# A change to a kernel

A Trainium2 kernel in Tile for eight cores. Each change is traced through the code before it is run; then its result is given, and at the end why.

## The inputs

From the reference program:

~~~python
D_MODEL = 1024
BATCH = 1
SEQ = 1024
DEPTH = 1
MIX_WIDTH = D_MODEL
HG_WIDTH = MIX_WIDTH // 2
HG_HEAD_DIM = 128
HG_HEADS = HG_WIDTH // HG_HEAD_DIM
GL_WIDTH = MIX_WIDTH - HG_WIDTH
GL_HEADS = 4
GL_DV = GL_WIDTH // GL_HEADS
GL_DK = GL_DV // 2
GL_QK = GL_HEADS * GL_DK
GATE_RANK = 16
GATE_TAU = 16.0
CHUNK = 16
N_GROUPS = 8
EXPERTS_PER_GROUP = 8
N_EXPERTS = N_GROUPS * EXPERTS_PER_GROUP
TOP_K = 2
D_EXPERT = D_MODEL // 2
MOE_BLOCK = 128
DEEPNORM_ALPHA = (2.0 * DEPTH) ** 0.25
DEEPNORM_BETA = (8.0 * DEPTH) ** -0.25
LN_EPS = 1e-5
IN_SPLITS = (HG_WIDTH, HG_WIDTH, HG_WIDTH, HG_WIDTH, GL_QK, GL_QK, GL_WIDTH, GATE_RANK, GL_WIDTH)
IN_COLS = sum(IN_SPLITS)
kernel_name = 'hymba_hgrn2_gla_hmoe_deepnorm'
_drawn_inputs = setup_float32
def setup_float32(seed: int = 0) -> dict:
    key = jax.random.key(0)
    ks = jax.random.split(key, 20)
    L = DEPTH
    f32 = jnp.float32
    def nrm(k, shape, scale):
        return jax.random.normal(k, shape, f32) * scale
    col_scale = jnp.concatenate([jnp.full((n,), DEEPNORM_BETA if i in (2, 6) else 1.0, f32)
                                 for i, n in enumerate(IN_SPLITS)])
    return {
        'x': nrm(ks[0], (BATCH, SEQ, D_MODEL), 1.0),
        'w_in': nrm(ks[1], (L, D_MODEL, IN_COLS), D_MODEL ** -0.5) * col_scale,
        'w_a2': nrm(ks[2], (L, GATE_RANK, GL_QK), GATE_RANK ** -0.5),
        'b_a': nrm(ks[3], (L, GL_QK), 0.1),
        'lb_logits': nrm(ks[4], (L + 1, HG_WIDTH), 0.5),
        'norm_h': 1.0 + nrm(ks[5], (L, HG_WIDTH), 0.02),
        'norm_g': 1.0 + nrm(ks[6], (L, GL_WIDTH), 0.02),
        'w_out': nrm(ks[7], (L, MIX_WIDTH, D_MODEL), MIX_WIDTH ** -0.5 * DEEPNORM_BETA),
        'ln1_g': 1.0 + nrm(ks[8], (L, D_MODEL), 0.02),
        'ln1_b': nrm(ks[9], (L, D_MODEL), 0.02),
        'w_group_router': nrm(ks[10], (L, D_MODEL, N_GROUPS), D_MODEL ** -0.5),
        'w_expert_router': nrm(ks[11], (L, D_MODEL, N_EXPERTS), D_MODEL ** -0.5),
        'w_gate': nrm(ks[12], (L, N_EXPERTS, D_MODEL, D_EXPERT), D_MODEL ** -0.5 * DEEPNORM_BETA),
        'w_up': nrm(ks[13], (L, N_EXPERTS, D_MODEL, D_EXPERT), D_MODEL ** -0.5 * DEEPNORM_BETA),
        'w_down': nrm(ks[14], (L, N_EXPERTS, D_EXPERT, D_MODEL), D_EXPERT ** -0.5 * DEEPNORM_BETA),
        'ln2_g': 1.0 + nrm(ks[15], (L, D_MODEL), 0.02),
        'ln2_b': nrm(ks[16], (L, D_MODEL), 0.02),
    }
def setup_float32(seed=0):
    import zlib
    import numpy as np
    out = dict(_drawn_inputs(seed))
    spreads = {}
    factors = {'w_a2': 2.684,
     'b_a': 6.441,
     'norm_h': 8.0,
     'norm_g': 8.0,
     'ln1_g': 2.947,
     'ln1_b': 2.803,
     'ln2_g': 2.863,
     'ln2_b': 2.858}
    for name, (base, spread) in spreads.items():
        noise = np.random.default_rng([zlib.crc32(name.encode()), seed]).standard_normal(out[name].shape)
        drawn = base * np.exp(spread * noise) if base else spread * noise
        out[name] = __import__('jax').numpy.asarray(drawn.astype(out[name].dtype))
    for name, factor in factors.items():
        out[name] = (out[name] * factor).astype(out[name].dtype)
    return out
def setup_inputs():
    return {k: jnp.asarray(v).astype(jnp.bfloat16) for k, v in setup_float32(0).items()}
~~~

## The kernel

This version passes the check below. Parts that the changes do not touch are left out, as marked.

~~~python
import numpy as np
import concourse.bass as bass
from concourse import mybir
from concourse.replica_groups import get_dma_mask_from_physical, logical_to_physical_core_id
from concourse.libnrt import PhysicalAddress
AXES = ("core_a", "core_b", "hbm")
NC = 8
T, D = 1024, 1024
CE = 64
NB = 2
CAP = 16 * NB
ALPHA = 2.0 ** 0.25
EPS = 1e-5
NMETA = 16
ROW = D + NMETA
BF = mybir.dt.bfloat16
F32 = mybir.dt.float32
I32 = mybir.dt.int32
U32 = mybir.dt.uint32
U8 = mybir.dt.uint8
ALU = mybir.AluOpType
ACT = mybir.ActivationFunctionType
AX = mybir.AxisListType
GROUPS = [list(range(NC))]
def input_shard_spec():
    return {}
def _const_table():
    cols = {}
    parts = []
    def add(name, a):
        a = np.asarray(a, np.float32)
        cols[name] = (sum(p.shape[1] for p in parts), a.shape[1])
        parts.append(a)
# ... lines 34 to 37 left out
    add("io8", np.tile(np.arange(8), (128, 1)))
    add("io32m", np.tile(np.arange(CAP) - 256, (128, 1)))
    add("ioCm", np.tile(np.arange(CE) - 256, (128, 1)))
    add("gsub", np.tile(np.repeat(np.arange(8), 8), (128, 1)))
    return np.concatenate(parts, 1).astype(np.float32), cols
def _core_table():
    t = np.zeros((NC, 128, 8), np.float32)
    for c in range(NC):
        hg = c < 4
        t[c, :, 0] = 1.0 if hg else 0.0
        if hg:
            t[c, :, 2] = 128 ** -0.5
        else:
            t[c, :64, 1] = 1.0
            t[c, :64, 2] = 64 ** -0.5
        t[c, :, 3] = 1.0 if hg else 1.0 / 16.0
        t[c, :, 4] = 0.0 if hg else 1.0
        t[c, :, 5] = -t[c, :, 3]
        t[c, :, 6] = -t[c, :, 4]
    return t
def kernel(tc, ins, outs):
    nc = tc.nc
    ctab, cc = _const_table()
    consts = nc.inline_tensor(ctab.astype(mybir.dt.np(BF)), name="consts_bf")
    cores = nc.inline_tensor(_core_table(), name="core_scalars")
    sp = nc.sync
    V, A, G, PE = nc.vector, nc.scalar, nc.gpsimd, nc.tensor
    x2 = ins["x"][0]
    w_in = ins["w_in"][0]
    from contextlib import ExitStack
    with ExitStack() as es:
        kp = es.enter_context(tc.sbuf_pool(name="keep", bufs=1))
        wp = es.enter_context(tc.sbuf_pool(name="wts", bufs=1))
        ct = kp.tile([128, ctab.shape[1]], BF, name="ct")
        core = kp.tile([128, 8], F32, name="core")
        def C(name):
            o, n = cc[name]
            return ct[:, o:o + n]
        def core_col(i):
            return core[:, i:i + 1]
        xa = wp.tile([128, 8, 1024], BF, name="xa", tag="xa")
        w4 = wp.tile([128, 8, 512], BF, name="w4", tag="w4")
        wga = kp.tile([128, 8, 16], BF, name="wga")
        xr = x2.rearrange("(b p) d -> p b d", p=128)
        sp.dma_start(out=ct[:], in_=consts[:, :])
        sp.dma_start(out=xa[:, 0:2, :], in_=xr[:, 0:2, :])
        pid = nc.sync.partition_id()
        g = pid // 4
# ... lines 86 to 88 left out
        def off(e, lo, hi):
            return nc.s_assert_within(sp.snap(e), lo, hi, skip_runtime_bounds_check_because="a fixed function of the core index, which lies in range(8)")
        off_f = off(512 + hh * 128 + g * 1792 + m * 64, 0, 2560)
        off_q = off(hh * 128 + g * 2048 + m * 64, 0, 2304)
        wr = lambda o, n: w_in[:, bass.ds(o, n)].rearrange("(k p) c -> p k c", p=128)
        sp.dma_start(out=xa[:, 2:4, :], in_=xr[:, 2:4, :])
        sp.dma_start(out=wga[:], in_=w_in[:, 3072:3088].rearrange("(k p) c -> p k c", p=128))
        sp.dma_start(out=w4[:, :, 128:256], in_=wr(off_f, 128))
        pid_sp = off(pid * 1, 0, 7)
        sp.dma_start(out=core[:], in_=cores[bass.ds(pid_sp, 1), :, :].rearrange("o p c -> (o p) c"))
        off_a = off(h4 * 64, 0, 192)
        off_h = off(h4 * 128, 0, 384)
        a2r = kp.tile([128, 64], BF, name="a2r")
        V.memset(a2r[:], 0.0)
        sp.dma_start(out=a2r[64:80, :], in_=ins["w_a2"][0, :, bass.ds(off_a, 64)])
        bar = kp.tile([1, 128], BF, name="bar")
        V.memset(bar[:], 0.0)
        sp.dma_start(out=bar[:, 0:64], in_=ins["b_a"][:, bass.ds(off_a, 64)])
        lbr = kp.tile([128, 2], BF, name="lbr")
        sp.dma_start(out=lbr[:], in_=ins["lb_logits"][:, bass.ds(off_h, 128)].rearrange("l p -> p l"))
        sp.dma_start(out=xa[:, 4:6, :], in_=xr[:, 4:6, :])
        sp.dma_start(out=xa[:, 6:8, :], in_=xr[:, 6:8, :])
        sp.dma_start(out=w4[:, :, 0:128], in_=wr(off_q, 128))
        off_v = off(1024 + h4 * 128 + g * 1536, 0, 3088)
        off_g = off(1536 + h4 * 128 + g * 1552, 0, 3472)
        sp.dma_start(out=w4[:, :, 256:384], in_=wr(off_v, 128))
        sp.dma_start(out=w4[:, :, 384:512], in_=wr(off_g, 128))
        gnr = kp.tile([128, 2], BF, name="gnr")
        sp.dma_start(out=gnr[:, 0:1], in_=ins["norm_h"][0, bass.ds(off_h, 128)].rearrange("(p o) -> p o", o=1))
        sp.dma_start(out=gnr[:, 1:2], in_=ins["norm_g"][0, bass.ds(off_h, 128)].rearrange("(p o) -> p o", o=1))
        off_t = off(pid * 128, 0, 896)
        off_e = off(pid * 8, 0, 56)
        wmine = {n: ins[n][0, bass.ds(off_e, 8)] for n in ("w_gate", "w_up", "w_down")}
        xm = kp.tile([128, 1024], BF, name="xm")
        lnp = kp.tile([128, 2, 8], BF, name="lnp")
        lnr = kp.tile([4, 1024], BF, name="lnr")
        SLOT = [("A0", "B0"), ("A1", "B1"), ("A2", "B2"), ("xa", "w4"), ("A3", "B3"), ("xT", "B5"), ("A0", "B0"), ("A1", "B1")]
        wts = []
        chain = []
        def wdma(out, in_):
            i = sp.dma_start(out=out, in_=in_)
            if len(chain) >= 4:
                tc.add_manual_dep(i.ins, chain[-4].ins.name,
                                  mybir.DependencyInfo(mybir.DependencyClass.Sync, mybir.DependencyReason.DATA),
                                  reason="weight stream depth")
            chain.append(i)
        def load_expert(e, pool=None, poolA=None):
            ta, tb = SLOT[e]
            wgu = (poolA or pool or wp).tile([128, 2, 8, 512], BF, name=f"wgu{e}", tag=ta)
            wd = (pool or wp).tile([128, 4, 1024], BF, name=f"wd{e}", tag=tb)
            for j, n in enumerate(("w_gate", "w_up")):
                for k in range(0, 8, 2):
                    wdma(wgu[:, j, k:k + 2], wmine[n][e].rearrange("(p k) f -> p k f", p=128)[:, k:k + 2])
            for k in range(4):
                wdma(wd[:, k], wmine["w_down"][e, k * 128:(k + 1) * 128, :])
            wts.append((wgu, wd))
        load_expert(0)
        sp.dma_start(out=xm[:], in_=x2[bass.ds(off_t, 128), :])
        for i, n in enumerate(("ln1_g", "ln1_b")):
            sp.dma_start(out=lnp[:, i, :], in_=ins[n][0, :].rearrange("(p k) -> p k", p=128))
        for i, n in enumerate(("ln1_g", "ln1_b", "ln2_g", "ln2_b")):
            sp.dma_start(out=lnr[i:i + 1, :], in_=ins[n][:, :])
        onesb = kp.tile([128, 128], BF, name="onesb")
        V.memset(onesb[:], 1.0)
        rsel = kp.tile([4, 4, 128], BF, name="rsel")
        V.tensor_copy(rsel[:], C("ident")[0:4, 0:4].unsqueeze(2).to_broadcast([4, 4, 128]))
        zer = kp.tile([128, 128], BF, name="zer")
        V.memset(zer[:], 0.0)
        eps = kp.tile([128, 1], F32, name="eps")
        V.memset(eps[:], EPS)
        c40 = kp.tile([128, 1], F32, name="c40")
        V.memset(c40[:], 40.0)
        identb, trib = C("ident"), C("tri")
        identf = kp.tile([128, 128], F32, name="identf")
        G.tensor_copy(identf[:], identb)
        warm = kp.tile([128, 1], F32, name="warm")
        A.preload_act_table_set("natural_log_exp_and_others")
        idh = kp.tile([128, 2, 128], BF, name="idh")
# ... lines 167 to 169 left out
        lbd = kp.tile([128, 8], F32, name="lbd")
        Ahg, Bhg, lnB = lbd[:, 2:3], lbd[:, 3:4], lbd[:, 5:6]
        gain = kp.tile([128, 2], F32, name="gain")
        oT = kp.tile([128, 8, 128], BF, name="oT")
        orx = kp.tile([128, 8, 128], BF, name="orx")
        xT = wp.tile([128, 8, 1024], BF, name="xT", tag="xT")
        with tc.sbuf_pool(name="mix", bufs=1) as mp, tc.psum_pool(name="psA", bufs=1) as pA:
            def H4(name, tag=None, bufs=1, shape=(128, 512), dt=F32):
                return mp.tile(list(shape), dt, name=name, tag=tag or name, bufs=bufs)
            def H2(name, tag=None, bufs=1, shape=(128, 4, 128)):
                return mp.tile(list(shape), BF, name=name, tag=tag or name, bufs=bufs)
            wrg = mp.tile([128, 8, 8], BF, name="wrg")
            wre = mp.tile([128, 8, 64], BF, name="wre")
            sp.dma_start(out=wrg[:], in_=ins["w_group_router"][0].rearrange("(p k) c -> p k c", p=128))
            sp.dma_start(out=wre[:], in_=ins["w_expert_router"][0].rearrange("(p k) c -> p k c", p=128))
            brow = mp.tile([1, 128], BF, name="brow")
            ones5 = mp.tile([1, 512], BF, name="ones5")
            V.memset(ones5[:], 1.0)
            caus = mp.tile([128, 128], U8, name="caus")
            G.tensor_copy(caus[:], C("causal"))
            glam = mp.tile([128, 8, 16], U8, name="glam")
            a2 = mp.tile([128, 128], BF, name="a2")
            V.memset(a2[:], 0.0)
            bm = H2("bm")
            G.memset(bm[:], 1.0)
            G.memset(bm[:, :, 0:1], 0.0)
            wup = pA.tile([128, 512], F32, name="wup", tag="pm", bufs=3)
            for i in range(22):
                PE.matmul(wup[:, 0:128], lhsT=zer[:], rhs=onesb[:], start=True, stop=True)
            def pj(name, shape=(128, 512), dt=F32):
                return pA.tile(list(shape), dt, name=name, tag="pj", bufs=3)
            def pm(name, shape=(128, 512), dt=F32):
                return pA.tile(list(shape), dt, name=name, tag="pm", bufs=3)
            def ptb(name):
                return pA.tile([128, 512], F32, name=name, tag="pt", bufs=2)
            tok = lambda h: slice(h * 512, h * 512 + 512)
            def proj(p, lo, h, w=None):
                for k in range(8):
                    lhsT = w4[:, k, lo:lo + 128] if w is None else w[:, k]
                    PE.matmul(p[:], lhsT=lhsT, rhs=xT[:, k, tok(h)], start=(k == 0), stop=(k == 7))
            st = [dict() for _ in range(2)]
            wz = mp.tile([128, 8, 128], BF, name="wz")
            def transposes(b, eng):
                pt = pA.tile([128, 8, 128], BF, name="pt", tag="pt", bufs=2)
                for k in range(8):
                    PE.transpose(pt[:, k, :], xa[:, b, k * 128:(k + 1) * 128], identb)
                (V.tensor_copy if eng is V else A.copy)(xT[:, :, b * 128:(b + 1) * 128], pt[:])
            def setup():
                V.tensor_copy(glam[:], core_col(4).unsqueeze(2).to_broadcast([128, 8, 16]))
                V.copy_predicated(w4[:, :, 192:208], glam[:], wga[:])
                V.tensor_scalar(wz[:], w4[:, :, 128:256], core_col(0), None, ALU.mult)
                V.tensor_scalar(a2[:, 0:64], a2r[:], core_col(4), None, ALU.mult)
                V.tensor_scalar(brow[:], bar[:], core[0:1, 4:5], None, ALU.mult)
                V.tensor_tensor(lbd[:, 0:1], lbr[:, 1:2], lbr[:, 0:1], ALU.subtract)
                V.tensor_scalar(lbd[:, 0:1], lbd[:, 0:1], 80.0, None, ALU.min)
                A.activation(lbd[:, 1:2], lbd[:, 0:1], ACT.Exp)
                V.tensor_scalar(lbd[:, 1:2], lbd[:, 1:2], 1.0, None, ALU.add)
                V.reciprocal(lbd[:, 1:2], lbd[:, 1:2])
                V.tensor_tensor(lbd[:, 2:3], lbd[:, 1:2], core_col(0), ALU.mult)
                V.tensor_tensor(lbd[:, 3:4], core_col(0), lbd[:, 2:3], ALU.subtract)
                V.tensor_scalar(lbd[:, 4:5], lbd[:, 3:4], 1e-18, None, ALU.max)
                A.activation(lbd[:, 5:6], lbd[:, 4:5], ACT.Ln)
            def p1(h):
                st[h]["p1"] = pj("p1")
                proj(st[h]["p1"], 128, h)
            def pgb(h):
                st[h]["pgb"] = H2("pgb", shape=(128, 512), bufs=2)
                A.copy(st[h]["pgb"][:], st[h]["p1"][:])
            def zhf(h, ks):
                if "z" not in st[h]:
                    st[h]["z"] = pj("zp") if h == 0 else ptb("zp")
                z = st[h]["z"]
                for k in ks:
                    PE.matmul(z[:], lhsT=wz[:, k], rhs=xT[:, k, tok(h)], start=(k == 0), stop=False)
            def zgk(h):
                z = st[h]["z"]
                PE.matmul(z[:], lhsT=brow[:], rhs=ones5[:], start=False, stop=False)
                PE.matmul(z[:], lhsT=a2[:], rhs=st[h]["pgb"][:], start=False, stop=True)
            def zm(h):
                st[h]["zm"] = H4("zm")
                V.tensor_scalar(st[h]["zm"][:], st[h]["z"][:], -40.0, None, ALU.max)
            def gateA(h):
                s = st[h]
                s["ee"], s["l2"], s["l1"], s["sg"] = H4("ee"), H4("l2"), H4("l1", bufs=2), H4("sg", bufs=2)
                A.activation(s["ee"][:], s["zm"][:], ACT.Exp, scale=-1.0)
                A.activation(s["l2"][:], s["ee"][:], ACT.Ln, bias=1.0)
                A.activation(s["l1"][:], s["ee"][:], ACT.Ln, bias=1.0, scale=Ahg)
            def sgA(h):
                s = st[h]
                A.activation(s["sg"][:], s["l2"][:], ACT.Exp, scale=-1.0, bias=lnB)
            def logs(h):
                s = st[h]
                l2c = H4("l2c")
                V.scalar_tensor_tensor(l2c[:], s["z"][:], core_col(6), s["l2"][:], ALU.mult, ALU.max)
                V.tensor_tensor(s["l1"][:], s["l1"][:], l2c[:], ALU.subtract)
            def scan(h):
                s = st[h]
                s["bb"] = H4("bb", bufs=2, shape=(128, 4, 128))
                V.tensor_tensor_scan(s["bb"][:].rearrange("p n c -> p (n c)"), bm[:].rearrange("p n c -> p (n c)"), s["l1"][:], 0.0, ALU.mult, ALU.add)
            def kk(h):
                s = st[h]
                s["kk"] = H4("kk", bufs=2)
                V.scalar_tensor_tensor(s["kk"][:], s["p1"][:], core_col(1), s["sg"][:], ALU.mult, ALU.subtract)
            def pq(h):
                st[h]["pq"] = pm("pq")
                proj(st[h]["pq"], 0, h)
            def pv(h):
                s = st[h]
                s["pv"] = pj("pv", (128, 4, 128))
                for n in range(4):
                    b = 4 * h + n
                    for k in range(8):
                        PE.matmul(s["pv"][:, n, :], lhsT=xT[:, k, b * 128:(b + 1) * 128], rhs=w4[:, k, 256:384], start=(k == 0), stop=(k == 7))
            def vA(h):
                st[h]["v"] = H2("v", bufs=2)
                A.copy(st[h]["v"][:], st[h]["pv"][:])
            def pg(h):
                st[h]["pg"] = ptb("pg")
                proj(st[h]["pg"], 384, h)
            def geA(h):
                s = st[h]
                ge = s["ge"] = H4("ge", bufs=2)
                A.activation(ge[:], s["pg"][:], ACT.Relu, bias=c40[:])
                A.activation(ge[:], ge[:], ACT.Exp, scale=-1.0, bias=c40[:])
                A.activation(ge[:], ge[:], ACT.Ln, bias=1.0)
                A.activation(ge[:], ge[:], ACT.Exp, scale=-1.0)
            def gT(h):
                ge = st[h]["ge"]
                V.tensor_tensor(ge[:], ge[:], st[h]["pg"][:], ALU.mult)
                st[h]["gT"] = ge
            def t0(h):
                s = st[h]
                s["t0"] = H4("t0", bufs=2, shape=(128, 4, 8, 16))
                b4 = s["bb"][:].rearrange("p n (i c) -> p n i c", c=16)
                V.tensor_tensor(s["t0"][:], b4, b4[:, :, :, 7].unsqueeze(3).to_broadcast([128, 4, 8, 16]), ALU.subtract)
            def tbG(h):
                s = st[h]
                mid = s["bb"][:].rearrange("p n (i c) -> p n i c", c=16)[:, :, :, 7]
                bE = s["bb"][:].rearrange("p n (i c) -> p n i c", c=32)[:, :, :, 31]
                tb = s["tb"] = H4("tb", shape=(128, 4, 32), bufs=2)
                mp_ = mid.rearrange("p n (g e) -> p n g e", e=2)
                G.tensor_tensor(tb[:, :, 0:4], mp_[:, :, :, 1], mp_[:, :, :, 0], ALU.subtract)
                G.tensor_tensor(tb[:, :, 4:12].rearrange("p n (g e) -> p n g e", e=2), bE.unsqueeze(3).to_broadcast([128, 4, 4, 2]), mp_, ALU.subtract)
                G.tensor_copy(tb[:, :, 12:14], mid[:, :, 0:2])
                G.tensor_tensor(tb[:, :, 14:20].rearrange("p n (g e) -> p n g e", e=2), mp_[:, :, 1:4], bE[:, :, 0:3].unsqueeze(3).to_broadcast([128, 4, 3, 2]), ALU.subtract)
                G.tensor_tensor(tb[:, :, 29:30], bE[:, :, 1:2], bE[:, :, 0:1], ALU.subtract)
                G.tensor_tensor(tb[:, :, 30:32], bE[:, :, 2:3].to_broadcast([128, 4, 2]), bE[:, :, 0:2], ALU.subtract)
                G.tensor_tensor(tb[:, :, 20:24], bE[:, :, 3:4].to_broadcast([128, 4, 4]), bE, ALU.subtract)
                G.memset(tb[:, :, 24:25], 0.0)
                G.tensor_copy(tb[:, :, 25:29], bE)
            flat = lambda t: t[:].rearrange("p n i c -> p (n i c)")
            def ekA(h):
                s = st[h]
                s["ek"] = H4("ek", bufs=2)
                A.activation(s["ek"][:], flat(s["t0"]), ACT.Exp, scale=core_col(5))
            def eqA(h):
                s = st[h]
                s["eq"] = H4("eq", bufs=2)
                A.activation(s["eq"][:], flat(s["t0"]), ACT.Exp, scale=core_col(3))
            def tbA(h):
                tb = st[h]["tb"]
                A.activation(tb[:], tb[:], ACT.Exp, scale=core_col(3))
            eo = lambda t, e: t[:].rearrange("p (n g e c) -> p n g e c", n=4, g=4, e=2)[:, :, :, e]
            bc = lambda t, n: t.unsqueeze(3).to_broadcast([128, 4, t.shape[2], n])
            def keys1(h):
                s = st[h]
                s["kte"] = H2("kte", bufs=2, shape=(128, 4, 4, 16))
                s["kw"] = H2("kw", bufs=2, shape=(128, 4, 4, 2, 16))
                V.scalar_tensor_tensor(s["kte"][:], eo(s["kk"], 0), Bhg, eo(s["ek"], 0), ALU.add, ALU.mult)
                V.scalar_tensor_tensor(s["kw"][:, :, :, 1], eo(s["kk"], 1), Bhg, eo(s["ek"], 1), ALU.add, ALU.mult)
            def qh(h):
                s = st[h]
                s["qh"] = H2("qh", bufs=2)
                V.scalar_tensor_tensor(s["qh"][:].rearrange("p n c -> p (n c)"), s["pq"][:], core_col(2), s["eq"][:], ALU.mult, ALU.mult)
            def keys2(h):
                s = st[h]
                tb, kte, kw = s["tb"], s["kte"], s["kw"]
                kg = H2("kg", bufs=2, shape=(128, 4, 4, 2, 16))
                tk = tb[:, :, 4:12].rearrange("p n (g e) -> p n g e", e=2)
                V.tensor_tensor(kg[:, :, :, 0], kte[:], bc(tk[:, :, :, 0], 16), ALU.mult)
                V.tensor_tensor(kg[:, :, :, 1], kw[:, :, :, 1], bc(tk[:, :, :, 1], 16), ALU.mult)
                s["kgf"] = kg[:].rearrange("p n g e c -> p n g (e c)")
                V.tensor_tensor(kw[:, :, :, 0], kte[:], bc(tb[:, :, 0:4], 16), ALU.mult)
            def keE(h, E):
                s = st[h]
                s["ke"] = H2("ke", bufs=2)
                E.tensor_tensor(s["ke"][:].rearrange("p n (i c) -> p n i c", c=32), s["kgf"], bc(s["tb"][:, :, 20:24], 32), ALU.mult)
            def kx(h):
                s = st[h]
                s["kx"] = H2("kx", bufs=2, shape=(128, 4, 3, 32))
                V.tensor_tensor(s["kx"][:, :, 1:3], s["kgf"][:, :, 0:2], bc(s["tb"][:, :, 30:32], 32), ALU.mult)
                V.tensor_tensor(s["kx"][:, :, 0:1], s["kgf"][:, :, 0:1], bc(s["tb"][:, :, 29:30], 32), ALU.mult)
            def qgG(h):
                s = st[h]
                s["qg"] = H2("qg", bufs=2)
                G.tensor_tensor(s["qg"][:].rearrange("p n (i c) -> p n i c", c=16), s["qh"][:].rearrange("p n (i c) -> p n i c", c=16), bc(s["tb"][:, :, 12:20], 16), ALU.mult)
            def qeG(h):
                s = st[h]
                s["qe"] = H2("qe", bufs=2)
                G.tensor_tensor(s["qe"][:].rearrange("p n (i c) -> p n i c", c=32), s["qg"][:].rearrange("p n (i c) -> p n i c", c=32), bc(s["tb"][:, :, 24:28], 32), ALU.mult)
            cf = lambda t: t.rearrange("p e c -> p (e c)")
            def scores0(h):
                s = st[h]
                s["scT"] = H2("scT", bufs=2)
                G.memset(s["scT"][:], 0.0)
            def scores(h):
                s = st[h]
                psc = s["psc"] = pm("psc", (128, 4, 128))
                PE.matmul(psc[:].rearrange("p a b -> p (a b)"), lhsT=zer[:], rhs=bm[:].rearrange("p n c -> p (n c)"), start=True, stop=False, skip_group_check=True)
                def mm(r0, n, c0, lhsT, rhs):
                    PE.matmul(psc[r0:r0 + lhsT.shape[1], n, c0:c0 + rhs.shape[1]], lhsT=lhsT, rhs=rhs, start=False, stop=True, skip_group_check=True)
                qh, qg, kgf, kx = s["qh"], s["qg"], s["kgf"], s["kx"]
                for n in range(4):
                    for i in range(4):
                        mm(32 * i, n, 32 * i, s["kte"][:, n, i], qh[:, n, 32 * i:32 * i + 16])
                        mm(32 * i, n, 32 * i + 16, cf(s["kw"][:, n, i]), qh[:, n, 32 * i + 16:32 * i + 32])
                for n in range(4):
                    mm(0, n, 32, kgf[:, n, 0], qg[:, n, 32:64])
                    mm(32, n, 64, kgf[:, n, 1], qg[:, n, 64:96])
                    mm(64, n, 96, kgf[:, n, 2], qg[:, n, 96:128])
                    mm(0, n, 64, kx[:, n, 0], qg[:, n, 64:96])
                    mm(0, n, 96, cf(kx[:, n, 1:3]), qg[:, n, 96:128])
            def mask(h):
                V.copy_predicated(st[h]["scT"][:], caus[:].unsqueeze(1).to_broadcast([128, 4, 128]), st[h]["psc"][:])
            def pk(h):
                s = st[h]
                s["pk"] = pj("pk", (128, 4, 128), BF)
                for n in range(4):
                    PE.transpose(s["pk"][:, n, :], s["ke"][:, n, :], identb)
            def kTA(h):
                s = st[h]
                s["kT"] = H2("kT", bufs=2)
                A.copy(s["kT"][:], s["pk"][:])
            def pu(h):
                s = st[h]
                s["pu"] = pm("pu", (128, 4, 128))
                for n in range(4):
                    PE.matmul(s["pu"][:, n, :], lhsT=s["kT"][:, n, :], rhs=s["v"][:, n, :], start=True, stop=True)
            Sbs = [None]
            Sst = [None]
            def state(h):
                s = st[h]
                for n in range(4 if h == 0 else 3):
                    Sn = mp.tile([128, 128], F32, name="S", tag="S", bufs=3)
                    if h == 0 and n == 0:
                        V.tensor_copy(Sn[:], s["pu"][:, n, :])
                    else:
                        V.scalar_tensor_tensor(Sn[:], Sst[0][:], s["tb"][:, n, 28:29], s["pu"][:, n, :], ALU.mult, ALU.add)
                    Sb = mp.tile([128, 128], BF, name="Sb", tag="Sb", bufs=7)
                    A.copy(Sb[:], Sn[:])
                    Sst[0] = Sn
                    Sbs.append(Sb)
            def po(h):
                s = st[h]
                s["po"] = pj("po", (128, 4, 128))
                for n in range(4):
                    Sb = Sbs[4 * h + n]
                    PE.matmul(s["po"][:, n, :], lhsT=s["v"][:, n, :], rhs=s["scT"][:, n, :], start=True, stop=Sb is None)
                    if Sb is not None:
                        PE.matmul(s["po"][:, n, :], lhsT=Sb[:], rhs=s["qe"][:, n, :], start=False, stop=True)
            def sqA(h):
                s = st[h]
                s["sq"] = H2("sq", shape=(128, 512))
                A.activation(s["sq"][:], s["po"][:].rearrange("p n c -> p (n c)"), ACT.Square)
            def pss(h):
                s = st[h]
                s["pss"] = pm("pss")
                PE.matmul(s["pss"][:], lhsT=onesb[:], rhs=s["sq"][:], start=True, stop=True)
            def og(h):
                s = st[h]
                s["og"] = H4("og")
                V.tensor_tensor(s["og"][:], s["po"][:].rearrange("p n c -> p (n c)"), s["gT"][:], ALU.mult)
            def rrA(h):
                s = st[h]
                s["rr"] = H4("rr")
                A.activation(s["rr"][:], s["pss"][:], ACT.Ln, scale=1.0 / 128, bias=eps[:])
                A.activation(s["rr"][:], s["rr"][:], ACT.Exp, scale=-0.5)
            oT_done = {}
            def fin(h):
                s = st[h]
                oT_done[h] = V.scalar_tensor_tensor(oT[:, 4 * h:4 * h + 4, :].rearrange("p n c -> p (n c)"), s["og"][:], gain[:, 1:2], s["rr"][:], ALU.mult, ALU.mult)
            def gains():
                V.tensor_scalar(gain[:, 0:1], gnr[:, 1:2], core_col(4), None, ALU.mult)
                V.scalar_tensor_tensor(gain[:, 1:2], gnr[:, 0:1], core_col(0), gain[:, 0:1], ALU.mult, ALU.add)
            ET = mybir.EngineType
            with tc.manual_schedule(engines={ET.PE, ET.Activation, ET.DVE, ET.Pool}):
                transposes(0, V)
                transposes(1, A)
                transposes(2, V)
                transposes(3, A)
                setup()
                p1(0)
                pgb(0)
                transposes(4, V)
                transposes(5, A)
                zhf(0, range(0, 4))
                transposes(6, V)
                transposes(7, A)
                zhf(0, range(4, 8))
                zgk(0)
                zm(0)
                p1(1)
                gateA(0)
                sgA(0)
                zhf(1, range(8))
                pgb(1)
                zgk(1)
                logs(0)
                scan(0)
                zm(1)
                scores0(0)
                scores0(1)
                pq(0)
                tbG(0)
                t0(0)
                gateA(1)
                ekA(0)
                kk(0)
                pq(1)
                sgA(1)
                logs(1)
                scan(1)
                tbA(0)
                eqA(0)
                tbG(1)
                keys1(0)
                pv(0)
                t0(1)
                qh(0)
                qgG(0)
                vA(0)
                ekA(1)
                keys2(0)
                keE(0, G)
                pg(0)
                qeG(0)
                tbA(1)
                eqA(1)
                kk(1)
                kx(0)
                keys1(1)
                pv(1)
                geA(0)
                qh(1)
                qgG(1)
                scores(0)
                pk(0)
                keys2(1)
# ... lines 518 to 522 left out
                pk(1)
                kTA(1)
                mask(0)
                pu(0)
                scores(1)
                pu(1)
                state(0)
                gains()
                mask(1)
                state(1)
                gT(0)
                pg(1)
                po(0)
                sqA(0)
                pss(0)
                geA(1)
                og(0)
                rrA(0)
                po(1)
                sqA(1)
                pss(1)
                fin(0)
                gT(1)
                og(1)
                rrA(1)
                fin(1)
            wrf = kp.tile([128, 8, 72], F32, name="wrf")
            wrt = kp.tile([128, 8, 72], BF, name="wrt")
            lnpf = kp.tile([128, 2, 8], F32, name="lnpf")
            G.tensor_copy(lnpf[:], lnp[:])
# ... lines 553 to 555 left out
            def router_prep():
                pcs = pA.tile([128, 2, 72], F32, name="pcs", tag="pm", bufs=3)
                for j in range(2):
                    for k in range(8):
                        PE.matmul(pcs[:, j, :], lhsT=lnp[:, j, k:k + 1].to_broadcast([128, 128]), rhs=wrt[:, k, :], start=(k == 0), stop=(k == 7))
                lcst = kp.tile([128, 72], F32, name="lcst")
                A.copy(lcst[:], pcs[:, 1, :])
                wcm = kp.tile([128, 72], F32, name="wcm")
                A.activation(wcm[:], pcs[:, 0, :], ACT.Copy, scale=1.0 / D)
                G.tensor_tensor(wrf[:], wrf[:], wcm[:].unsqueeze(1).to_broadcast([128, 8, 72]), ALU.subtract)
                return lcst
            lcst = router_prep()
        wout = wp.tile([128, 8, 1024], BF, name="wout", tag="xT")
        load_expert(1)
        for k in range(0, 8, 2):
            wdma(wout[:, k:k + 2], ins["w_out"][0].rearrange("(k p) d -> p k d", p=128)[:, k:k + 2])
        n0 = len(chain)
        load_expert(2)
        tc.add_manual_dep(chain[n0 + 4].ins, oT_done[1].ins.name, mybir.DependencyInfo(mybir.DependencyClass.Sync, mybir.DependencyReason.DATA),
                          reason="the exchange of the heads first")
        load_expert(3)
        rp = es.enter_context(tc.sbuf_pool(name="post", bufs=1))
        load_expert(4, rp)
        def table_after(name, inst):
            p = A.preload_act_table_set(name)
            tc.add_manual_dep(p.ins, inst.ins.name, mybir.DependencyInfo(mybir.DependencyClass.Sync, mybir.DependencyReason.DATA),
                              reason="table set order")
        def keep_warm(pool, tag, lhsT, rhs, n):
            f = pool.tile([128, 512], F32, name="kw", tag=tag, bufs=2 if tag == "pgu" else 1)
            for _ in range(n):
                PE.matmul(f[:], lhsT=lhsT, rhs=rhs, start=True, stop=True)
        with tc.collective(replica_groups=GROUPS, shared_outs=[orx[:]], sems=1) as co:
            inc = co.remote_dma_broadcast_einops(orx[:], oT[:], remote_sem=co.sems[0], rearrange="R P S F -> S P R F")
            co.wait_inc(co.sems[0], inc, acquire=[orx[:]])
        T_ = lambda name, shape, dt=F32, **k: rp.tile(list(shape), dt, name=name, **k)
        def ln_stats(src, pfx):
            sx = T_(pfx + "st", (128, 2, 6))
            for i in range(2):
                V.bn_stats(sx[:, i, :], src(i))
            mv = T_(pfx + "mv", (128, 2))
            V.bn_aggr(mv[:], sx[:].rearrange("p a b -> p (a b)"))
            rs = T_(pfx + "rs", (128, 1))
            A.activation(rs[:], mv[:, 1:2], ACT.Ln, bias=eps[:])
            A.activation(rs[:], rs[:], ACT.Exp, scale=-0.5)
            return mv, rs
        zz = T_("zz", (128, 1024))
        xh = T_("xh", (128, ROW), BF)
        PT = T_("PT", (128, NB, 128), BF)
# ... lines 604 to 609 left out
        P = T_("P", (128, NB, 8, 16), BF)
        with tc.psum_pool(name="psD", bufs=1) as pD:
            ph = [pD.tile([128, 512], F32, name=f"ph{hf}") for hf in range(2)]
            for hf in range(2):
                for j in range(2):
                    PE.matmul(ph[hf][:], lhsT=idh[:, j, :], rhs=xm[:, hf * 512:hf * 512 + 512], start=(j == 0), stop=False)
            keep_warm(pD, "kw", identb, oT[:, 4:8, :].rearrange("p n c -> p (n c)"), 3)
            for hf in range(2):
                for k in range(8):
                    PE.matmul(ph[hf][:], lhsT=orx[:, k, :], rhs=wout[:, k, hf * 512:hf * 512 + 512], start=False, stop=(k == 7))
                A.copy(zz[:, hf * 512:hf * 512 + 512], ph[hf][:])
            mv, rs = ln_stats(lambda i: ph[i][:], "l1")
            x1T = T_("x1T", (128, 8, 128))
            zk = zz[:].rearrange("p (d k) -> p k d", k=8)
            for hf in range(2):
                px = pD.tile([128, 4, 128], F32, name=f"px{hf}", tag=f"px{hf}")
                for k in range(4):
                    PE.transpose(px[:, k, :], zk[:, hf * 4 + k, :], identf[:])
                if hf == 0:
                    V.tensor_copy(x1T[:, 0:4, :], px[:])
                else:
                    A.copy(x1T[:, 4:8, :], px[:])
            pr = pD.tile([128, 72], F32, name="pr", tag="pr")
# ... lines 633 to 637 left out
            keep_warm(pD, "kw", identb, xh[:, 512:1024], 5)
            A.activation(xh[:, 0:512], zz[:, 0:512], ACT.Identity, scale=rs[:], bias=nmr[:])
            lg = T_("lg", (128, 72))
            V.scalar_tensor_tensor(lg[:], pr[:], rs[:], lcst[:], ALU.mult, ALU.add)
# ... lines 642 to 648 left out
            pp = pD.tile([128, 8], F32, name="pp", tag="pr")
            PE.matmul(pp[:], lhsT=trib, rhs=oh8[:], start=True, stop=True)
            oh64 = T_("oh64", (128, 64))
            V.tensor_scalar(oh64[:], C("gsub"), gi[:], 1.0, ALU.is_equal, ALU.subtract)
            em = T_("em", (128, 64))
            V.scalar_tensor_tensor(em[:], oh64[:], 1e30, lg[:, 8:72], ALU.mult, ALU.add)
            pm = T_("pm", (128, 8))
            V.scalar_tensor_tensor(pm[:], oh8[:], -256.0, pp[:], ALU.mult, ALU.add)
            V.tensor_tensor(
                P[:], C("io32m").rearrange("p (b i) -> p b i", b=NB).unsqueeze(2).to_broadcast([128, NB, 8, 16]),
                pm[:].unsqueeze(1).unsqueeze(3).to_broadcast([128, NB, 8, 16]), ALU.is_equal)
            e8 = T_("e8", (128, 8))
            ei8 = T_("ei8", (128, 8), U32)
# ... lines 662 to 686 left out
            for b in range(NB):
                lt = P[:, b, :, :].rearrange("p s i -> p (s i)")
                for hf in range(2):
                    px2 = pD.tile([128, 512], F32, name="px2", tag=f"ph{hf}")
# ... lines 691 to 695 left out
                pmt = pD.tile([128, NMETA], F32, name="pmt", tag="pmt")
                PE.matmul(pmt[:], lhsT=lt, rhs=xh[:, 1024:ROW], start=True, stop=True)
                V.tensor_copy(xs[:, b, 1024:ROW], pmt[:])
            for b in range(NB):
                ptp = pD.tile([128, 128], BF, name="ptp", tag="ptp")
# ... lines 701 to 709 left out
        NS = 8 * CE
        xeT = T_("xeT", (128, 8, NS), BF)
        Q = T_("Q", (128, 4, NB, 128), BF)
# ... lines 713 to 715 left out
        with tc.psum_pool(name="psG", bufs=1) as pG, tc.sbuf_pool(name="mo", bufs=2) as op:
            lnb = T_("lnb", (128, 3, 1024), BF)
            x1a = T_("x1a", (128, 1024))
            for i in range(4):
                for hf in range(2):
                    c5 = slice(hf * 512, hf * 512 + 512)
                    pl = pG.tile([128, 512], F32, name="pl", tag=f"c{(2 * i + hf) % 4}")
# ... lines 723 to 727 left out
            pps = pG.tile([128, NB, 8], F32, name="pps", tag="py", bufs=2)
# ... lines 729 to 738 left out
            def gather(eh):
                cs = slice(eh * NS // 2, (eh + 1) * NS // 2)
                for k in range(8):
                    pxe = pG.tile([128, NS // 2], F32, name="pxe", tag=f"c{k % 4}")
                    for b in range(NB):
                        PE.matmul(pxe[:], lhsT=xgk[:, b, k, :], rhs=Pe[:, b, 4 * eh:4 * eh + 4].rearrange("p e c -> p (e c)"),
                                  start=(b == 0), stop=(b == NB - 1))
                    if k % 2 == 0:
                        V.tensor_scalar(xeT[:, k, cs], pxe[:], lnpf[:, 0, k:k + 1], lnpf[:, 1, k:k + 1], ALU.mult, ALU.add)
                    else:
                        A.activation(xeT[:, k, cs], pxe[:], ACT.Identity, scale=lnpf[:, 0, k:k + 1], bias=lnpf[:, 1, k:k + 1])
# ... lines 750 to 752 left out
            def up(e):
                wgu = wts[e][0]
                es_ = slice(e * CE, e * CE + CE)
                pgu = pG.tile([128, 2, 4, CE], F32, name="pgu", tag="pgu", bufs=2)
# ... lines 757 to 761 left out
                sl = op.tile([128, 4, CE], F32, name="sl")
# ... lines 763 to 765 left out
                hT = op.tile([128, 4, CE], BF, name="hT", bufs=3)
                V.tensor_tensor(hT[:], sl[:], pgu[:, 1], ALU.mult)
                hTs[e] = hT
            def down(p):
                y = yy[:, p % 2]
                for hf in range(2):
                    c5 = slice(hf * 512, hf * 512 + 512)
                    py = pG.tile([128, 512], F32, name="py", tag="py", bufs=2)
                    order = [(fm, e) for fm in range(4) for e in range(2)] if p < 3 else [(fm, e) for e in range(2) for fm in range(4)]
                    for fm, e in order:
                        PE.matmul(py[e * CE:e * CE + CE, :], lhsT=hTs[2 * p + e][:, fm, :], rhs=wts[2 * p + e][1][:, fm, c5],
                                  start=(fm == 0), stop=(fm == 3), skip_group_check=True)
                    ycopy.append((V.tensor_copy if hf == 0 else A.copy)(y[:, c5], py[:]))
                return y
            def combine(p, y):
                for hf in range(2):
                    for b in range(NB):
                        PE.matmul(pcmb[b][hf][:], lhsT=Q[:, p, b, :], rhs=y[:, hf * 512:hf * 512 + 512],
                                  start=(p == 0), stop=(p == 3))
# ... lines 785 to 789 left out
            for b in range(NB):
                pq2 = pG.tile([128, 4, 128], BF, name="pq2", tag="py", bufs=2)
# ... lines 792 to 796 left out
            pcn = pG.tile([128, 2, 8], F32, name="pcn", tag="py", bufs=2)
# ... lines 798 to 807 left out
            pcmb = [[pG.tile([128, 512], F32, name=f"pc{b}{hf}", tag=f"c{2 * b + hf}") for hf in range(2)] for b in range(NB)]
            for p in range(4):
# ... lines 810 to 812 left out
                if p == 0:
                    load_expert(7)
                    ar = op.tile([128, 1], F32, name="ar", bufs=1)
# ... lines 816 to 820 left out
                    tc.add_manual_dep(i0.ins, ycopy[0].ins.name, mybir.DependencyInfo(mybir.DependencyClass.Sync, mybir.DependencyReason.DATA),
# ... lines 822 to 832 left out
        def dense_experts():
            fb = rp.tile([128, 2048], F32, name="fb", tag="xeT")
            hb = rp.tile([128, 4096], BF, name="hb", tag="B3")
# ... lines 836 to 843 left out
            wgu = wp.tile([128, 2, 8, 512], BF, name="wgud", tag="A2")
            wd = wp.tile([128, 4, 1024], BF, name="wdd", tag="B2")
            with tc.psum_pool(name="psF", bufs=1) as pF:
                ptx = pF.tile([128, 8, 128], BF, name="ptx")
# ... lines 848 to 851 left out
                with tc.For_i(0, 64, 1) as e:
# ... lines 853 to 858 left out
                    pd = [pF.tile([128, 4, 128], F32, name=f"pd{j}") for j in range(2)]
# ... lines 860 to 869 left out
                    for hf in range(2):
                        pyd = pF.tile([128, 512], F32, name=f"pyd{hf}")
# ... lines 872 to 888 left out
        with tc.psum_pool(name="psH", bufs=1) as pH:
            pz = [pH.tile([128, 512], F32, name=f"pz{hf}") for hf in range(2)]
# ... lines 891 to 905 left out
        oall = wp.tile([128, 8, 1024], BF, name="oall", tag="xa")
# ... lines 907 to 924 left out
~~~

## The check

Each version is built for the chip and then run in the instruction-level simulator with its race detector on. The run must end, and the outputs must be finite and agree with the reference within bounds. A version can fail by a data race, a semaphore race, a deadlock, NaN or inf, wrong values, a read of memory that it has not written, or a refusal by the build. The simulator fills memory that was never written with NaN and refuses most reads of bytes that still belong to an earlier tile. Tile gives a tile its slot at its first write; tiles of one tag take their slots in the order in which the code first writes them, while other ready work may be reordered; a deadlock over slots is found when the kernel is built.

## Change 1, to the kernel above

~~~diff
--- before.py
+++ after.py
@@ -101,9 +101,9 @@
         a2r = kp.tile([128, 64], BF, name="a2r")
         V.memset(a2r[:], 0.0)
         sp.dma_start(out=a2r[64:80, :], in_=ins["w_a2"][0, :, bass.ds(off_a, 64)])
-        bar = kp.tile([1, 128], BF, name="bar")
+        bar = kp.tile([128, 1], BF, name="bar")
         V.memset(bar[:], 0.0)
-        sp.dma_start(out=bar[:, 0:64], in_=ins["b_a"][:, bass.ds(off_a, 64)])
+        sp.dma_start(out=bar[0:64, :], in_=ins["b_a"][0, bass.ds(off_a, 64)].rearrange("(p o) -> p o", o=1))
         lbr = kp.tile([128, 2], BF, name="lbr")
         sp.dma_start(out=lbr[:], in_=ins["lb_logits"][:, bass.ds(off_h, 128)].rearrange("l p -> p l"))
         sp.dma_start(out=xa[:, 4:6, :], in_=xr[:, 4:6, :])
@@ -132,12 +132,14 @@
                                   mybir.DependencyInfo(mybir.DependencyClass.Sync, mybir.DependencyReason.DATA),
                                   reason="weight stream depth")
             chain.append(i)
-        def load_expert(e, pool=None, poolA=None):
+        def load_expert(e, pool=None, poolA=None, between=None):
             ta, tb = SLOT[e]
             wgu = (poolA or pool or wp).tile([128, 2, 8, 512], BF, name=f"wgu{e}", tag=ta)
             wd = (pool or wp).tile([128, 4, 1024], BF, name=f"wd{e}", tag=tb)
             for j, n in enumerate(("w_gate", "w_up")):
                 for k in range(0, 8, 2):
+                    if between and j == 1 and k == 0:
+                        between()
                     wdma(wgu[:, j, k:k + 2], wmine[n][e].rearrange("(p k) f -> p k f", p=128)[:, k:k + 2])
             for k in range(4):
                 wdma(wd[:, k], wmine["w_down"][e, k * 128:(k + 1) * 128, :])
@@ -182,9 +184,7 @@
             wre = mp.tile([128, 8, 64], BF, name="wre")
             sp.dma_start(out=wrg[:], in_=ins["w_group_router"][0].rearrange("(p k) c -> p k c", p=128))
             sp.dma_start(out=wre[:], in_=ins["w_expert_router"][0].rearrange("(p k) c -> p k c", p=128))
-            brow = mp.tile([1, 128], BF, name="brow")
-            ones5 = mp.tile([1, 512], BF, name="ones5")
-            V.memset(ones5[:], 1.0)
+            bcol = mp.tile([128, 1], F32, name="bcol")
             caus = mp.tile([128, 128], U8, name="caus")
             G.tensor_copy(caus[:], C("causal"))
             glam = mp.tile([128, 8, 16], U8, name="glam")
@@ -194,7 +194,7 @@
             G.memset(bm[:], 1.0)
             G.memset(bm[:, :, 0:1], 0.0)
             wup = pA.tile([128, 512], F32, name="wup", tag="pm", bufs=3)
-            for i in range(22):
+            for i in range(32):
                 PE.matmul(wup[:, 0:128], lhsT=zer[:], rhs=onesb[:], start=True, stop=True)
             def pj(name, shape=(128, 512), dt=F32):
                 return pA.tile(list(shape), dt, name=name, tag="pj", bufs=3)
@@ -208,7 +208,6 @@
                     lhsT = w4[:, k, lo:lo + 128] if w is None else w[:, k]
                     PE.matmul(p[:], lhsT=lhsT, rhs=xT[:, k, tok(h)], start=(k == 0), stop=(k == 7))
             st = [dict() for _ in range(2)]
-            wz = mp.tile([128, 8, 128], BF, name="wz")
             def transposes(b, eng):
                 pt = pA.tile([128, 8, 128], BF, name="pt", tag="pt", bufs=2)
                 for k in range(8):
@@ -217,9 +216,8 @@
             def setup():
                 V.tensor_copy(glam[:], core_col(4).unsqueeze(2).to_broadcast([128, 8, 16]))
                 V.copy_predicated(w4[:, :, 192:208], glam[:], wga[:])
-                V.tensor_scalar(wz[:], w4[:, :, 128:256], core_col(0), None, ALU.mult)
                 V.tensor_scalar(a2[:, 0:64], a2r[:], core_col(4), None, ALU.mult)
-                V.tensor_scalar(brow[:], bar[:], core[0:1, 4:5], None, ALU.mult)
+                V.tensor_scalar(bcol[:], bar[:], core_col(4), None, ALU.mult)
                 V.tensor_tensor(lbd[:, 0:1], lbr[:, 1:2], lbr[:, 0:1], ALU.subtract)
                 V.tensor_scalar(lbd[:, 0:1], lbd[:, 0:1], 80.0, None, ALU.min)
                 A.activation(lbd[:, 1:2], lbd[:, 0:1], ACT.Exp)
@@ -235,19 +233,20 @@
             def pgb(h):
                 st[h]["pgb"] = H2("pgb", shape=(128, 512), bufs=2)
                 A.copy(st[h]["pgb"][:], st[h]["p1"][:])
-            def zhf(h, ks):
-                if "z" not in st[h]:
-                    st[h]["z"] = pj("zp") if h == 0 else ptb("zp")
-                z = st[h]["z"]
-                for k in ks:
-                    PE.matmul(z[:], lhsT=wz[:, k], rhs=xT[:, k, tok(h)], start=(k == 0), stop=False)
-            def zgk(h):
-                z = st[h]["z"]
-                PE.matmul(z[:], lhsT=brow[:], rhs=ones5[:], start=False, stop=False)
-                PE.matmul(z[:], lhsT=a2[:], rhs=st[h]["pgb"][:], start=False, stop=True)
-            def zm(h):
-                st[h]["zm"] = H4("zm")
-                V.tensor_scalar(st[h]["zm"][:], st[h]["z"][:], -40.0, None, ALU.max)
+            def p2(h):
+                st[h]["p2"] = pj("p2")
+                PE.matmul(st[h]["p2"][:], lhsT=a2[:], rhs=st[h]["pgb"][:], start=True, stop=True)
+            def zz_(h):
+                s = st[h]
+                p2s = H4("p2s", tag="l2c")
+                A.activation(p2s[:], s["p2"][:], ACT.Identity, bias=bcol[:])
+                s["z"], s["zm"] = H4("z", bufs=2), H4("zm")
+                V.scalar_tensor_tensor(s["z"][:], s["p1"][:], core_col(0), p2s[:], ALU.mult, ALU.add)
+                V.tensor_scalar(s["zm"][:], s["z"][:], -40.0, None, ALU.max)
+            def fill(n):
+                w = pm("wup2")
+                for i in range(n):
+                    PE.matmul(w[:, 0:128], lhsT=zer[:], rhs=onesb[:], start=True, stop=True)
             def gateA(h):
                 s = st[h]
                 s["ee"], s["l2"], s["l1"], s["sg"] = H4("ee"), H4("l2"), H4("l1", bufs=2), H4("sg", bufs=2)
@@ -455,6 +454,7 @@
             with tc.manual_schedule(engines={ET.PE, ET.Activation, ET.DVE, ET.Pool}):
                 transposes(0, V)
                 transposes(1, A)
+                fill(10)
                 transposes(2, V)
                 transposes(3, A)
                 setup()
@@ -462,30 +462,27 @@
                 pgb(0)
                 transposes(4, V)
                 transposes(5, A)
-                zhf(0, range(0, 4))
+                p2(0)
                 transposes(6, V)
+                zz_(0)
                 transposes(7, A)
-                zhf(0, range(4, 8))
-                zgk(0)
-                zm(0)
                 p1(1)
                 gateA(0)
+                pgb(1)
                 sgA(0)
-                zhf(1, range(8))
-                pgb(1)
-                zgk(1)
                 logs(0)
+                pq(0)
                 scan(0)
-                zm(1)
+                p2(1)
+                zz_(1)
                 scores0(0)
                 scores0(1)
-                pq(0)
                 tbG(0)
+                gateA(1)
                 t0(0)
-                gateA(1)
-                ekA(0)
                 kk(0)
                 pq(1)
+                ekA(0)
                 sgA(1)
                 logs(1)
                 scan(1)
@@ -498,17 +495,18 @@
                 qh(0)
                 qgG(0)
                 vA(0)
+                pg(0)
                 ekA(1)
                 keys2(0)
                 keE(0, G)
-                pg(0)
+                pv(1)
                 qeG(0)
                 tbA(1)
                 eqA(1)
                 kk(1)
                 kx(0)
                 keys1(1)
-                pv(1)
+                pg(1)
                 geA(0)
                 qh(1)
                 qgG(1)
@@ -526,24 +524,23 @@
                 pu(0)
                 scores(1)
                 pu(1)
+                geA(1)
                 state(0)
                 gains()
                 mask(1)
                 state(1)
                 gT(0)
-                pg(1)
+                gT(1)
                 po(0)
                 sqA(0)
                 pss(0)
-                geA(1)
                 og(0)
                 rrA(0)
                 po(1)
                 sqA(1)
                 pss(1)
+                og(1)
                 fin(0)
-                gT(1)
-                og(1)
                 rrA(1)
                 fin(1)
             wrf = kp.tile([128, 8, 72], F32, name="wrf")
@@ -566,13 +563,14 @@
                 return lcst
             lcst = router_prep()
         wout = wp.tile([128, 8, 1024], BF, name="wout", tag="xT")
-        load_expert(1)
-        for k in range(0, 8, 2):
-            wdma(wout[:, k:k + 2], ins["w_out"][0].rearrange("(k p) d -> p k d", p=128)[:, k:k + 2])
+        def load_wout():
+            for k in range(0, 8, 2):
+                wdma(wout[:, k:k + 2], ins["w_out"][0].rearrange("(k p) d -> p k d", p=128)[:, k:k + 2])
         n0 = len(chain)
+        load_expert(1, between=load_wout)
+        tc.add_manual_dep(chain[n0 + 13].ins, oT_done[1].ins.name, mybir.DependencyInfo(mybir.DependencyClass.Sync, mybir.DependencyReason.DATA),
+                          reason="the exchange of the heads first")
         load_expert(2)
-        tc.add_manual_dep(chain[n0 + 4].ins, oT_done[1].ins.name, mybir.DependencyInfo(mybir.DependencyClass.Sync, mybir.DependencyReason.DATA),
-                          reason="the exchange of the heads first")
         load_expert(3)
         rp = es.enter_context(tc.sbuf_pool(name="post", bufs=1))
         load_expert(4, rp)
~~~

### Trace

1. The diff, hunk by hunk.
 - `bar` turns from [1,128] to [128,1] BF; the `b_a` DMA fills `bar[0:64, :]`.
 - `load_expert` gains `between`, called at j == 1, k == 0.
 - `brow`, `ones5` and `wz` go; `bcol` [128,1] F32 comes. The warm-up loop goes from 22 to 32 matmuls.
 - `setup` drops the `wz` product and writes `bcol`.
 - `zhf`, `zgk`, `zm` become `p2` (tag pj), `zz_` (SBUF tags l2c, z, zm) and `fill` (tag pm).
 - The manual schedule is reordered: `pq(0)`, `pg`, `pv(1)`, `geA(1)`, `gT(1)`, `og(1)`.
 - `wout` is loaded inside expert 1's stream; the manual dependency moves to `chain[n0 + 13]`.

2. Bias path. `ins["b_a"][0, bass.ds(off_a, 64)].rearrange("(p o) -> p o", o=1)` gives [64,1], matching `bar[0:64, :]`. `V.memset(bar[:], 0.0)` writes partitions 64 to 127, so `bcol[:] = bar * core_col(4)` reads only written bytes. On cores 0 to 3 the column is 0; on cores 4 to 7 it is 1. Every byte of `bcol` has a writer before `zz_` reads it.

3. Does the new z equal the old one? Old: x·(w4·core0) + bias + a2ᵀ·pgb. New: `p2s = p2 + bcol`, then `z = p1 * core_col(0) + p2s`. On cores 0 to 3, a2 and bcol are zero, so z = p1. On cores 4 to 7, core_col(0) is 0, so z = p2 + bias. `V.copy_predicated(w4[:, :, 192:208], ...)` still precedes `p1(0)`. The values agree.

4. Operand legality in `zz_`. The ScalarE activation reads `p2` in PSUM and writes SBUF with a [128,1] bias. `V.scalar_tensor_tensor(s["z"][:], s["p1"][:], core_col(0), p2s[:], ...)` has one PSUM tensor, `p1`; the Trainium skill's PSUM page allows a VectorE instruction one tensor input from PSUM, and p2s is in SBUF. In `logs`, z is now SBUF beside l2, both starting at partition 0. All are legal.

5. SBUF tags of `zz_`. Tag l2c has one slot, in first-write order p2s(0), l2c(0), p2s(1), l2c(1). p2s(0) ends at the DVE op in `zz_(0)`, ahead of `logs(0)`. l2c(0) ends inside `logs(0)`, ahead of `zz_(1)`. Tag zm has one slot; zm(0) ends with the first activation of `gateA(0)`, which for its data depends on nothing later than `zz_(0)`. Tag z has two slots. Each reuse finds its last reader earlier in the schedule.

6. Tag pj, three slots: p1(0), p2(0), p1(1), p2(1), pv(0), pv(1), pk(0), and so on. Does p2(1) have a slot? p1(0) lives to `kk(0)`, which stands after `zz_(1)` on DVE; p1(1) lives to `kk(1)`. p2(0) ends at the activation of `zz_(0)`, long before. The slots are taken from a free pool, so p2(1) gets p2(0)'s bank. pv(0) can follow p2(1), pv(1) can follow p1(0) after `kk(0)`, and pk(0) comes after `vA(0)` or `kk(1)`. No cycle under that rule.

7. Tag pm, three slots: wup, wup2, pq(0), then pq(1) in a bank freed by one of the warm-up tiles, which have only PE matmuls as accessors. psc(0) takes the other. pu(0) follows pq(0), whose reader `qh(0)` is earlier on DVE; psc(1) follows pq(1) after `qh(1)`; pu(1) follows psc(0) after `mask(0)`. `zer` and `onesb` are memset before `fill(10)`. Tag pt, two slots: after the eight transposes only pg(0) and pg(1) remain, one each. These close.

8. Moved gate work. `geA(1)` waits for `pg(1)`, which now stands earlier on PE; ge has two slots, so ge(0) and ge(1) coexist. `gT(1)` follows `gT(0)` on DVE and waits only for `geA(1)`, ahead of `state(0)`'s copies on ScalarE. No instruction behind them is needed.

9. The tail of the schedule. New order: `og(0)`, `rrA(0)`, `po(1)`, `sqA(1)`, `pss(1)`, `og(1)`, `fin(0)`, `rrA(1)`, `fin(1)`. Which tiles are live when `og(1)` writes? `s["og"] = H4("og")` takes the default of `def H4(name, tag=None, bufs=1, ...)`: tag og, one slot. The diff does not change that definition. og(0) is written by `og(0)` and read by `fin(0)`: `s["og"][:], gain[:, 1:2], s["rr"][:]`.

10. Run the two by hand. The slot holds og(0) from `V.tensor_tensor(s["og"][:], ...)` of h = 0. The first write of og(1) is the same DVE instruction of h = 1; it needs the slot, which is freed only after every accessor of og(0), `fin(0)` included. `fin(0)` is a DVE instruction too, and `tc.manual_schedule(engines={ET.PE, ET.Activation, ET.DVE, ET.Pool})` fixes DVE in the written order, where `og(1)` precedes `fin(0)`. So `og(1)` waits for `fin(0)`, and `fin(0)` stands behind `og(1)` in the same stream. In the old order `fin(0)` preceded `og(1)`, so the single slot sufficed.

11. Can anything open that cycle? A second slot would, but bufs is 1, and no other tile carries the tag og. Reordering by the scheduler would, but DVE is among the manually scheduled engines. Compare `rr`, also one slot: rr(1) is written by `rrA(1)`, after `fin(0)` in the list, and on ScalarE, so rr has no cycle of its own. `sq` is also single: sq(0) is read by `pss(0)` on PE before `sqA(1)`. Only og closes on itself.

12. The weight stream. `n0 = len(chain)` is taken before expert 1. Its four gate DMAs are n0 to n0+3, the wout DMAs n0+4 to n0+7, the up DMAs n0+8 to n0+11, the down DMAs n0+12 to n0+15. `chain[n0 + 13]` is the second down DMA, and it waits for `oT_done[1]`. The chained predecessors of later DMAs point backwards only. The wout writes into tag xT wait for the last xT readers, PE projections that do not depend on the stream. No second cycle arises here.

13. Weighing. The new reads all have writers and the arithmetic agrees. The pj reuse rests on the free-pool rule and closes under it. The og slot does not depend on timing: with one slot and a fixed DVE order, `og(1)` can never start and `fin(0)` can never be reached. That should surface as a slot deadlock while the kernel is being built, before any value is computed.

Verdict before the run: it deadlocks (chance of passing: 3 in 100).

### Result

The version deadlocked.

~~~text
concourse.bass_interp.DeadlockException: Deadlock detected!
Tile og_789 (needed by I-790, InstTensorTensor from kernel.py::440) is waiting for a slot of tag 'og' (without tag= or offset=, a tile's tag is its name) of pool 'mix' (bufs=1); all of that tag's slots are held by og_771.
Tile rr_792 (needed by I-793, InstActivation from kernel.py::444) is waiting for a slot of tag 'rr' (without tag= or offset=, a tile's tag is its name) of pool 'mix' (bufs=1); all of that tag's slots are held by rr_773.
If the tiles on a line above must be live at the same time, raise bufs= for their tag or give some of them another tag.
Core 0, ins I-791, InstTensorScalarPtr from kernel.py::449 deadlocked waiting for instruction I-790, InstTensorTensor from kernel.py::440 to start in instruction I-791
Core 0, ins I-794, InstActivation from kernel.py::445 deadlocked waiting for instruction I-793, InstActivation from kernel.py::444 to complete in instruction I-794
Core 0, ins I-795, InstTensorScalarPtr from kernel.py::449 deadlocked waiting for instruction I-790, InstTensorTensor from kernel.py::440 to complete in instruction I-795
Core 0, ins I-795, InstTensorScalarPtr from kernel.py::449 deadlocked waiting for instruction I-794, InstActivation from kernel.py::445 to complete in instruction I-795
Core 0, ins I-795, InstTensorScalarPtr from kernel.py::449 deadlocked waiting for instruction I-791, InstTensorScalarPtr from kernel.py::449 to start in instruction I-795
Core 0, ins I-826, BassTilePoolBoundary (release boundary of pool psA) from kernel.py::178 deadlocked waiting for instruction I-790, InstTensorTensor from kernel.py::440 to complete in instruction I-826
Core 0, ins I-826, BassTilePoolBoundary (release boundary of pool psA) from kernel.py::178 deadlocked waiting for instruction I-793, InstActivation from kernel.py::444 to complete in instruction I-826
[cut]
~~~

## Trying a fix

Steps 9 to 11 found it: og_789 is og(1)'s tile, og_771 is og(0)'s; I-790 is og(1), I-791 is fin(0). rr_792 at I-793 waits behind the same fin(0). Swapping the two schedule lines frees both slots without more SBUF.

~~~diff
--- before.py
+++ after.py
@@ -540,6 +540,6 @@
                 sqA(1)
                 pss(1)
+                fin(0)
                 og(1)
-                fin(0)
                 rrA(1)
                 fin(1)
~~~

`fin(0)` needs only og(0) and rr(0), made by `og(0)` and `rrA(0)` ahead of it. It then frees both single slots for `og(1)` and `rrA(1)`. No tile is added. `gT(1)` and `geA(1)` stay early. The remaining risk is a fault hidden behind the build's stop: the moved weight dependency could still fail. It looks sound. Chance of passing: 88 in 100.

The patched version passed the check.

The run confirms that swapping `fin(0)` and `og(1)` ends the deadlock and that it hid no second fault the check finds; the patched version was not run on a chip. The patch cures the fault and gives up only the early `og(1)`. `H4("og", bufs=2)`, 2 KiB more per partition, was not run. The forecast's "needs only og(0) and rr(0)" is false: `fin(0)` also reads `gain[:, 1:2]`, written earlier by `gains()`.

## Why change 1 failed

A tile's slot is free for the next tile of its tag only after every accessor of the old one, its last reader included. With one slot and both instructions on an engine listed in `tc.manual_schedule`, that reader has to stand first in the list. The default `bufs=1` of `H4` gives the single slot. Before the change `fin(0)` stood ahead of `og(1)`, with `gT(1)` between them, so the slot was free in time.

On a chip. The build stops while the instructions are being ordered, so no program exists and nothing reaches a chip.

The trace in hindsight. The verdict before the run was right. Steps 9, 10 and 11 decided it and hold. Step 11 says `rr` "has no cycle of its own"; the message lists `rr` too, but its held tile waits for the `fin(0)` that is already stuck, so that statement stands.

The patched version passes with no change other than the swap. That agrees with steps 5 to 8 and 12 on the tags `l2c`, `zm`, `pj`, `pm` and the weight stream, and with step 6, which rested on slots being taken from a free pool.

To carry over. When calls are reordered under a manual schedule, check at the first write of each new tile that its tag has a slot free, or one whose last use does not wait, on its own engine or through another, for anything behind that write. With `bufs=1` and both instructions on one engine, the last use of the old tile has to stand before the first write of the next.
